# A change to a kernel

A Trainium2 kernel in raw Bass. Each change is traced through the code before it is run; then its result is given, and at the end why.

## The inputs

From the reference program:

~~~python
D_MODEL = 1024
BATCH = 1
SEQ = 512
DEPTH = 1
EPS = 1e-6
NEG = -1e30
A_HEADS = 8
A_KV_HEADS = 2
A_HEAD_DIM = 64
WINDOW = 128
BLOCK = 128
N_BUCKETS = 32
MAX_DISTANCE = 128
B_HEADS = 8
Q_LORA = 384
KV_LORA = 256
NOPE_DIM = 64
ROPE_DIM = 32
V_DIM = 64
ROPE_THETA = 10000.0
A_WIDTH = A_HEADS * A_HEAD_DIM
B_WIDTH = B_HEADS * V_DIM
MIX_WIDTH = A_WIDTH + B_WIDTH
IN_SPLITS = (A_WIDTH, A_KV_HEADS * A_HEAD_DIM, A_KV_HEADS * A_HEAD_DIM, Q_LORA, KV_LORA, ROPE_DIM)
IN_WIDTH = sum(IN_SPLITS)
N_EXPERTS = 16
EXPERT_FF = 1024
CAPACITY_FACTOR = 2
GRID_W = 64
CTX_LEN = 256
N_MIXERS = 2
A_HEADS_2 = 4
A_DK = 128
A_DV = 256
N_DIR = 2
CHUNK = 64
D_FF = 2816
A_PROJ = 2 * A_HEADS_2 * A_DK + A_HEADS_2 * A_DV + D_MODEL + 2 * N_DIR * A_HEADS_2
N_A = sum(1 for i in range(DEPTH) if i % N_MIXERS == 0)
N_B = DEPTH - N_A
_drawn_inputs = setup_inputs
def setup_inputs(seed=0):
    out = dict(first_inputs(seed))
    for name, value in second_inputs(seed + 1).items():
        if name != "x":
            out[name + "_2"] = value
    return out
def setup_inputs(seed=0):
    import zlib
    import numpy as np
    out = dict(_drawn_inputs(seed))
    spreads = {}
    factors = {'a_sink': 8.0,
     'b_mod_2': 3.183,
     'g_mix_2': 3.853,
     'g_ffn_2': 5.35,
     'a_head_gain_2': 8.0,
     'f_b_conv_2': 8.0}
    for name, (base, spread) in spreads.items():
        noise = np.random.default_rng([zlib.crc32(name.encode()), seed]).standard_normal(out[name].shape)
        drawn = base * np.exp(spread * noise) if base else spread * noise
        out[name] = __import__('jax').numpy.asarray(drawn.astype(out[name].dtype))
    for name, factor in factors.items():
        out[name] = (out[name] * factor).astype(out[name].dtype)
    return out
~~~

## The kernel

This version passes the check below. Parts that the changes do not touch are left out, as marked.

~~~python
from contextlib import ExitStack
import math
import numpy as np
import concourse.bass as bass
from concourse import mybir
F32 = mybir.dt.float32
F32R = mybir.dt.float32r
ALU = mybir.AluOpType
ACT = mybir.ActivationFunctionType
AX = mybir.AxisListType
P = 128
S = 512
D = 1024
NT = S // P
KD = D // P
HALF = 512
# ... lines 17 to 21 left out
ZCH = 480
# ... lines 23 to 27 left out
CTXN = 256
NCT = CTXN // P
# ... lines 30 to 33 left out
SLOT = 2048
RINGN = 16
NCHUNK = 24 * PAIRS
RING = 0
W_IN, W_QB, W_KVB, W_O = 0, 11520, 13824, 16384
XR = 24576
PERS = 28672
T16 = 33280
Z = 37376
QKV = 43136
SPARE = 51328
WORDS = 53190
SHARED = {
    "pe_front": "pe_ln1 pe_vec pe_bvec pe_vec2 pe_xT pe_z pe_T",
    "pe_window": "pe_As pe_At pe_Ao pe_mod",
    "pe_latent": "pe_qb pe_kv pe_mc pe_bT pe_Bs pe_Bt pe_Bo pe_on",
    "pe_route": "pe_wo pe_h2T pe_lg pe_affT pe_posT",
# ... lines 51 to 54 left out
    "pe_mlstm": "pe_kr pe_rg pe_mb pe_Ms pe_St pe_Mo pe_yT pe_w2",
    "pe_ffn": "pe_hF pe_up pe_dn",
# ... lines 57 to 63 stand in the diff
    "act_ffn": "cv1 cs gh whi hh fin_a",
    "pool_mlstm": "vone kp dmm qs yo",
    "pool_ffn": "hl gl_lo",
    "dve_stats": "rs1e rs1 stA stA_e stA_r stC_e stC_r st2r st2e st2i rO1 rO3 rs2e rs2 rs3e rs3 rsAe rsA rsMe rsM rs4e rs4 rs5h rs5e rs5",
# ... lines 68 to 74 stand in the diff
    "act_ctx": "ssqc rscs xc hcT vc",
    "pe_ctx": "pe_hcT pe_vc",
# ... lines 77 to 90 left out
    def inc(self, name, key=0, by=1):
        shared = SEM_OF.get(name, name)
        self.count[shared] = self.count.get(shared, 0) + by
        self.here[name, key] = self.count[shared]
        return self.sem(name), by
    def at(self, name, key=0):
        return self.sem(name), self.value(name, key)
# ... lines 98 to 123 left out
def program(nc, I, out, known):
# ... lines 125 to 129 left out
    with ctx:
        M = Marks(nc, ctx, known)
        inc, at = M.inc, M.at
        base = -(-nc.sbuf_base // 32) * 32
        SB = ctx.enter_context(nc.sbuf_tensor("sb", [P, WORDS], F32))
        def place(name, off, n, dtype):
            return nc.alloc_sbuf_tensor_at(name, [P, n], dtype, offset=base + 4 * off)
        R_LOW = place("r_low", 0, 12288, F32R)
        R_MID = place("r_mid", 12288, 12288, F32R)
        R_TOP = place("r_top", T16, 9728, F32R)
# ... lines 140 to 144 left out
        def sb(off, *shape):
            n = int(np.prod(shape))
            v = SB[:, off:off + n]
            if len(shape) == 2:
                return v.rearrange("p (a b) -> p a b", a=shape[0])
            if len(shape) == 3:
                return v.rearrange("p (a b c) -> p a b c", a=shape[0], b=shape[1])
            return v
        def view(v, *shape):
            return v.rearrange("p (a b) -> p a b", a=shape[0])
        def bank(b, n=HALF):
            return PS[:, b * HALF:b * HALF + n]
# ... lines 157 to 170 left out
        ssq, rs = small(16), small(16)
        st = small(NT, 13)
        st2 = small(3, NT, 8)
        mxA, negA, sumA, esA = small(32), small(32), small(32), small(32)
        negB, sumB = small(32), small(32)
        mc = small(2, 48)
# ... lines 177 to 195 left out
        R_MOD = place("r_mod", MODROW, 3 * HALF, F32R)
        assert where[0] <= T16, where[0] - T16
        hot, outside, bvec = modrow[:, 0, :], modrow[:, 1, :], modrow[:, 2, :]
# ... lines 199 to 205 stand in the diff
        xT_lo = [place(f"r_xlo{k}", QKV + k * S, S, F32R) for k in range(KD)]
        junk = sb(QKV + 7168, D)
        zsq = sb(XR, NT, QKW)
        zqk = sb(Z, NT, QKW)
        zr = sb(Z + NT * QKW, NT, ZR)
        cqT = sb(Z, 5, S)
        qTa = sb(QKV, 4, S)
        kz = sb(QKV + 2048, 2, S)
# ... lines 214 to 220 stand in the diff
        pB = [sb(o, S) for o in (SPARE, SPARE + S, SPARE + 2 * S, Z + 4096)]
        pT = [[sb(XR + 2048 * g + 1024 * e, NT, 256) for e in range(2)] for g in range(2)]
        sqB = [sb(XR + 2560, 1280), sb(XR + 1024, 1280)]
        rope_t = sb(XR, 4 * 128)
        qkT_hi, qkT_lo = ([[place(f"r_{part}{j}{h}", o + 1024 * n + 512 * j, S, F32R)[0:BW, :] for j in range(2)]
                           for h, o in enumerate((Z, Z + 2048, RING + 6 * SLOT, RING + 7 * SLOT))] for n, part in enumerate(("bh", "bl")))
# ... lines 227 to 229 left out
        rO = mxA[:, 0:8]
        h2 = sb(Z, NT, D)
        h2T = sb(QKV + 4096, 2, KD, P)
        g2row = sb(QKV + 6144, D)
        junk2 = sb(SPARE + 512, D)
# ... lines 235 to 237 left out
        SLOT_AT = [RING + SLOT * n for n in range(12)] + [T16, T16 + SLOT]
# ... lines 239 to 246 left out
        yehi = place("r_yehi", YEHI, D, F32R)
        yelo = place("r_yelo", YE, D, F32R)
        ye = sb(YE, D)
        xe = place("x_rows", YEHI, D, F32)
        actT = [sb(Z + 4096, 4, P), sb(Z + 5120, 4, P)]
        GT = place("r_gt", SPARE, S, F32R)
        sil = act = sb(SPARE + 512, S)
        onehot = view(place("r_onehot", SPARE + 1024, NT * P, F32R)[:, :], NT)
# ... lines 255 to 258 left out
        kr = sb(MODROW, MH, NT, MDK)
        krc = sb(SPARE, NCT, MH * MDK)
# ... lines 261 to 267 stand in the diff
        Mn_lo = place("r_mnl", QKV + 6656, S, F32R)[0:36, :]
        ident_r = place("r_id", QKV + 7680, 40, F32R)[0:36, :]
        refs = sb(QKV + 7936, 7, 36)[0:36, :, :]
        gates = sb(Z, 5, ALLN)
        osig = sb(Z, NT, D)
        xs = sb(T16, NT, D)
        ym = sb(T16, NT, D)
        decay = [sb(QKV + 4096, 2, S), sb(QKV, 2, S)]
        qs = [sb(QKV + 5120, 2, S), sb(QKV + 1024, 2, S)]
        kp = [sb(o, 2 * 5, MDK).rearrange("p (d t) c -> p d t c", d=2) for o in (Z + 4096, QKV + 2048)]
        def state_at(h, d, i):
            n = 4 * d + i
            if n == 7:
                return sb(SPARE + 1024 + MDX * (h % 2), MDX)
# ... lines 282 to 352 left out
        bank_of = {}
        EXPERT_ORDER = [("g", 0), ("u", 0), ("g", 1), ("u", 1), ("y", 0), ("y", 1)]
        @block.tensor
        def _(pe):
            owner = {}
            turn = [0]
            def claim(b, *freed_by):
                for m in owner.get(b, ()):
                    pe.wait_ge(*at(*m))
                owner[b] = freed_by
                return b
# ... lines 364 to 368 left out
            def split_product(o, a_hi, a_lo, b_hi, b_lo, first, last):
                pe.matmul(o, a_hi, b_hi, start=first, stop=False)
                pe.matmul(o, a_hi, b_lo, start=False, stop=False)
                return pe.matmul(o, a_lo, b_hi, start=False, stop=last)
# ... lines 373 to 394 left out
            for half in range(2):
# ... lines 396 to 398 left out
                for k in range(KD):
# ... lines 400 to 412 left out
                    for i in range(6):
# ... lines 414 to 416 left out
                        tok, col = slice(t * P, (t + 1) * P), slice(c * ZCH, (c + 1) * ZCH)
# ... lines 418 to 520 left out
            def first_heads():
# ... lines 522 to 524 left out
                for t in range(NT):
                    if t == NT - 1:
                        mod_half(14)
                    pe.wait_ge(*at("qk", t))
# ... lines 529 to 534 left out
            def b_scores(u):
                h, n = b_unit(u)
                if u % 2 == 0:
                    pe.wait_ge(*at("ql_b", h))
                    pe.wait_ge(*at("kl_b", h))
# ... lines 540 to 542 left out
                split_product(bank(x), q_hi[:, c], q_lo[:, c], k_hi, k_lo, True, True).then_inc(*inc("pe_Bs", u))
            def b_values(g):
                x = fixed(7, ("Bo", g), ("oTb", g))
                for kk in range(NT):
                    for e in range(2):
                        if kk == 0:
                            pe.wait_ge(*at("ptB", 4 * g + 2 * e + 1))
# ... lines 550 to 553 left out
            def out_squares(i):
                x = fixed(7 if i else 4, ("on", i), ("rO1", i))
                pe.wait_ge(*(at("sumG", 7) if i else at("sumA", 3)))
                for t in range(NT):
                    mm = pe.matmul(bank(x)[:, t:t + 1], sumO[:, i, t * P:(t + 1) * P], ones[:, 0:1], start=True, stop=True)
                mm.then_inc(*inc("pe_on", i))
            pe.wait_ge(*at("kr_ready"))
# ... lines 561 to 565 left out
            for u in range(32):
                if u < 29:
                    b_scores(u + 3)
                x = fixed(3 + u % 2, ("Bt", u), ("ptB", u))
                pe.wait_ge(*at("Bp", u))
# ... lines 571 to 578 left out
                    b_values(u // 4 - 1)
            b_values(7)
# ... lines 581 to 589 stand in the diff
                    pe.wait_ge(*at("xc", tt))
                for k in range(KD):
                    if k % 2 == 0:
                        x = nb(("hcT", k // 2), ("hcT", k + 1), banks=7)
                    for tt in range(NCT):
# ... lines 595 to 598 left out
            def turn_affinities():
                x2 = nb("affT", ("affT", 0), banks=7)
                pe.wait_ge(*at("aff"))
# ... lines 602 to 611 stand in the diff
                        mm = pe.matmul(bank(bank_of["vc", tt]), hcT[:, k, tt * P:(tt + 1) * P], w_vc[:, k, :],
                                       start=(k == 0), stop=(k == KD - 1))
                        if k == KD // 2 - 1 and tt == NCT - 1:
# ... lines 615 to 621 stand in the diff
                    x = nb(("h2T", t, kh), ("h2T_" + "da"[kh], t), banks=7)
                    pe.wait_ge(*at("h2", (t, kh)))
                    for k in range(4):
                        tr = pe.transpose(bank(x)[:, k * P:(k + 1) * P], h2[:, t, (4 * kh + k) * P:(4 * kh + k + 1) * P], ident)
                    tr.then_inc(*inc("pe_h2T", (t, kh)))
            def logits(t):
                pe.wait_ge(*at("h2T_d", t))
                pe.wait_ge(*at("h2T_a", t))
                for k in range(KD):
                    mm = pe.matmul(PS[:, 7 * HALF + 16 * t:7 * HALF + 16 * (t + 1)], h2T[:, t % 2, k, :], wr[:, k, :],
# ... lines 632 to 655 stand in the diff
            for t in range(NT):
                tr = pe.transpose(bank(x)[:, t * 16:(t + 1) * 16], posr.bitcast(F32)[:, t * P:(t + 1) * P], ident[0:16, 0:16])
            tr.then_inc(*inc("pe_posT"))
            def gather(i):
                pe.wait_ge(*at("x_onehot", i))
                for hf in range(2):
                    claim(6 + hf, ("x_xe_" + "da"[hf], i))
                    for t in range(NT):
# ... lines 664 to 666 left out
                        for part in (h2hi, h2lo):
                            mm = pe.matmul(bank(6 + hf), onehot[:, t, :], part[t][:, hf * HALF:(hf + 1) * HALF],
                                           start=(t == 0 and part is h2hi), stop=(t == NT - 1 and part is h2lo))
# ... lines 670 to 1043 left out
        def _(eng):
            act_ = nc.scalar.activation
            def copy(o, i_, scale=1.0, bias=0.0):
                return act_(o, i_, ACT.Identity, bias=bias, scale=scale)
# ... lines 1048 to 1097 left out
            for t in range(NT):
# ... lines 1099 to 1101 left out
                copy(zr[:, t, 0:2 * ZCH - QKW], b[:, QKW - ZCH:ZCH], scale=rs[:, t:t + 1]).then_inc(*inc("z_a", (t, 1)))
# ... lines 1103 to 1130 left out
            def a_exp(b, parts):
                for i in parts:
# ... lines 1133 to 1136 left out
                    act_(t_, t_, ACT.Exp, bias=negA[:, x:x + 1], accum_out=sumA[:, x:x + 1]).then_inc(*inc("Ae", (b, i)))
# ... lines 1138 to 1147 left out
            for b in range(8):
# ... lines 1149 to 1158 left out
                if g == 0 and n >= 2:
                    eng.wait_ge(*at("sumA", n - 2))
# ... lines 1161 to 1166 left out
            eng.wait_ge(*at("krr"))
            eng.wait_ge(*at("As", (7, 3)))
            copy(kb.rearrange("p t (h w) -> p t h w", w=BW)[:, :, :, NOPE:BW],
                 zr[:, :, 768:800].unsqueeze(2).broadcast_to([P, NT, BH, ROPE])).then_inc(*inc("kr_ready"))
            for t in range(NT):
                s_ = sqB[t % 2]
                eng.wait_ge(*at("pe_qb", (t, 0)))
                copy(qb[:, t, 0:384], bank(bank_of["qb", t, 0], 384)).then_inc(*inc("qb_a", t))
                eng.wait_ge(*at("qb_d", t))
                eng.wait_ge(*at("qb_a", t))
# ... lines 1177 to 1182 left out
                copy(vb[:, t, 0:256].rearrange("p (h w) -> p h w", w=VD), src[:, :, NOPE:P]).then_inc(*inc("kv_a", t))
                eng.wait_ge(*at("kv_d", t))
                eng.wait_ge(*at("kv_a", t))
# ... lines 1186 to 1189 left out
            def b_q(h):
                if h >= 4:
                    eng.wait_ge(*at("pe_Bs", 8 * (h // 2 - 2) + 7))
                for j, (name, col) in enumerate((("qh", qcolB[0:BW, :]), ("kh", col2[0:BW, C_BKN:C_BKN + 1]))):
                    eng.wait_ge(*at("pe_bT", (h, j)))
                    x = bank_of["bT", h, j]
                    copy(qkT_hi[h % 4][j], PS[0:BW, x * HALF:(x + 1) * HALF], scale=col).then_inc(*inc(name, h))
            def b_exp(u):
                if u >= 4:
                    eng.wait_ge(*at("pe_Bt", u - 4))
                eng.wait_ge(*at("negB", u))
                act_(pB[u % 4], bank(bank_of["Bs", u]), ACT.Exp, bias=negB[:, u:u + 1],
                     accum_out=sumB[:, u:u + 1]).then_inc(*inc("Be", u))
            def b_out(g):
                eng.wait_ge(*at("pe_Bo", g))
                if g >= 4:
                    eng.wait_ge(*at("sumG", g - 2))
                act_(sqG[:, g % 2, :] if g >= 2 else sumO[:, 1, 256 * g:256 * g + 256], bank(bank_of["Bo", g], 256),
# ... lines 1208 to 1213 stand in the diff
                eng.wait_ge(*at("pe_mod", 15))
                copy(modrow[:, r, :], bank(5 + r)).then_inc(*inc("modrow", r))
            b_exp(0)
            b_exp(1)
            for u in range(32):
# ... lines 1219 to 1224 left out
                copy(pT[g % 2][j // 2][:, :, j % 2 * P:(j % 2 + 1) * P],
                     bank(bank_of["Bt", u]).rearrange("p (k q) -> p k q", k=NT)).then_inc(*inc("ptB", u))
                if u % 8 in (1, 4) and u < 24:
# ... lines 1228 to 1234 stand in the diff
                eng.wait_ge(*at("pe_h2T", (t, 1)))
                if t >= 2:
                    eng.wait_ge(*at("pe_lg", t - 2))
                copy(h2T[:, t % 2, 4:8, :], bank(bank_of["h2T", t, 1]).rearrange("p (k q) -> p k q", k=4)).then_inc(*inc("h2T_a", t))
                copy(h2hi[t][:, :], h2[:, t, :]).then_inc(*inc("h2hi", t))
            for t in range(NT):
                if t == NT - 1:
                    for k in range(KD):
                        eng.wait_ge(*at("pe_hcT", k // 2))
# ... lines 1244 to 1251 stand in the diff
                for hf in range(2):
                    eng.wait_ge(*at("x1", (t, 1, hf)))
                    act_(junk2[:, hf * HALF:(hf + 1) * HALF], x_res[:, t, hf * HALF:(hf + 1) * HALF], ACT.Square,
# ... lines 1255 to 1260 stand in the diff
                        if tt:
                            eng.wait_ge(*at("ssqc", tt - 1))
                        act_(sb(SLOT_AT[7], D), xc[tt], ACT.Square, accum_out=ssq[:, 12 + tt:13 + tt]).then_inc(*inc("ssqc", tt))
                if t == 1:
                    eng.wait_ge(*at("rsc"))
                    for tt in range(NCT):
                        copy(xc[tt], xc[tt], scale=rs[:, 12 + tt:13 + tt]).then_inc(*inc("xc", tt))
            h2_evac(3)
            eng.wait_ge(*at("lgm"))
# ... lines 1270 to 1272 left out
            for tt in range(NCT):
                eng.wait_ge(*at("pe_vc", tt))
# ... lines 1275 to 1316 left out
            for t in range(NT):
# ... lines 1318 to 1320 left out
                act_(sb(T16, D), x_res[:, t, :], ACT.Square, accum_out=ssq[:, 8 + t:9 + t]).then_inc(*inc("ssq3", t))
                if t == 1:
                    eng.wait_ge(*at("rs3", 0))
                    copy(xn[:, 0, :], x_res[:, 0, :], scale=rs[:, 8:9]).then_inc(*inc("xn_a", 0))
                eng.wait_ge(*at("rs3e", t))
                act_(rs[:, 8 + t:9 + t], rs[:, 8 + t:9 + t], ACT.Sqrt).then_inc(*inc("rs3s", t))
            eng.wait_ge(*at("rs3", NT - 1))
            copy(xn[:, NT - 1, HALF:D], x_res[:, NT - 1, HALF:D], scale=rs[:, 11:12]).then_inc(*inc("xn_a", NT - 1))
            def h_cols(k):
                eng.wait_ge(*at("pe_hT", k))
                act_(hT_x[k], bank(bank_of["hT", k]), ACT.Identity, scale=gs1[:, k:k + 1], bias=mc[:, 0, k:k + 1]).then_inc(*inc("hT_a", k))
# ... lines 1332 to 1541 left out
        def _(eng):
            ve = nc.vector
            def mean_eps(o, i_, n):
                return ve.tensor_scalar(o, i_, 1.0 / n, EPS, ALU.mult, ALU.add)
# ... lines 1546 to 1608 left out
            ve.tensor_tensor(kr, kr, st[:, :, 12:13].broadcast_to([P, NT, ROPE]), ALU.mult).then_inc(*inc("kr0"))
# ... lines 1610 to 1615 left out
            def a_soft1(b):
# ... lines 1617 to 1631 left out
                ve.tensor_tensor(esA[:, x], sink[:, 4 * g:4 * g + 4], negA[:, x], ALU.add).then_inc(*inc("esA0", b))
            def sum_a(n):
                eng.wait_ge(*at("sqA", 2 * n + 1))
                ve.tensor_reduce(sumO[:, 0, n * P:(n + 1) * P], sqA[:, n % 2, :, :].rearrange("p k q -> p q k"), AX.X,
                                 ALU.add).then_inc(*inc("sumA", n))
            eng.wait_ge(*at("bias_in"))
            a_soft1(0)
            for b in range(8):
# ... lines 1640 to 1644 left out
                ve.tensor_tensor(esA[:, x], esA[:, x], sumA[:, x], ALU.add).then_inc(*inc("Aden", b))
                eng.wait_ge(*at("Aden", b))
                ve.reciprocal(esA[:, x], esA[:, x]).then_inc(*inc("Arec", b))
# ... lines 1648 to 1660 left out
            eng.wait_ge(*at("kr0"))
            rotate(ve, rope_t, kr[:, :, 0:16], kr[:, :, 16:32], [tabk[:, j, :, :] for j in range(4)], (NT, 16), "krr", 0).then_inc(*inc("krr"))
            sum_a(3)
            def l_queries(t):
                eng.wait_ge(*at("pe_qb", (t, 1)))
                ve.tensor_copy(qb[:, t, 384:768], bank(bank_of["qb", t, 1], 384)).then_inc(*inc("qb_d", t))
# ... lines 1667 to 1671 left out
            def l_keys(t):
# ... lines 1673 to 1675 left out
                ve.tensor_copy(vb[:, t, 256:512].rearrange("p (h w) -> p h w", w=VD), src[:, :, NOPE:P]).then_inc(*inc("kv_d", t))
            def l_key_sums(t):
                eng.wait_ge(*at("sqBk", t))
                ve.tensor_reduce(st2[:, 1, t, :], sqB[t % 2][:, 768:1280].rearrange("p (h w) -> p h w", w=NOPE), AX.X,
                                 ALU.add).then_inc(*inc("st2r", t))
                eng.wait_ge(*at("st2r", t))
                mean_eps(st2[:, 0:2, t, :], st2[:, 0:2, t, :], NOPE)
                mean_eps(st2[:, 2, t, :], st2[:, 2, t, :], ROPE).then_inc(*inc("st2e", t))
            def l_norm(t):
                eng.wait_ge(*at("st2s", t))
                ve.reciprocal(st2[:, :, t, :], st2[:, :, t, :]).then_inc(*inc("st2i", t))
# ... lines 1687 to 1690 left out
                a.then_inc(*inc("qkn", t))
            def l_rotate(t):
                q3 = qb[:, t, :].rearrange("p (h w) -> p h w", w=BW)
                eng.wait_ge(*at("qkn", t))
                rotate(ve, rope_t, q3[:, :, NOPE:NOPE + 16], q3[:, :, NOPE + 16:BW],
                       [tabq[:, j, t, :].unsqueeze(1).broadcast_to([P, BH, 16]) for j in range(4)], (BH, 16), "qrr", t).then_inc(*inc("qk", t))
# ... lines 1697 to 1707 left out
            def mod_cols():
                for r in range(3):
                    eng.wait_ge(*at("pe_mc", r))
                    src = bank(bank_of["mc", r]).rearrange("p (q j w) -> p j q w", q=4, j=4)
                    for v in range(2):
                        a = ve.tensor_tensor(mc[:, v, 16 * r:16 * r + 16].rearrange("p (j q) -> p j q", j=4), src[:, :, :, v],
                                             col1[:, C_BMOD + 16 * r:C_BMOD + 16 * r + 16].rearrange("p (j q) -> p j q", j=4), ALU.add)
                    a.then_inc(*inc("mc", r))
                eng.wait_ge(*at("mc", 2))
                for o, sc, g in ((gs1, mc[:, 0, 8:16], C_GMIX), (gsc, mc[:, 1, 8:16], C_GMIX), (gs2, mc[:, 0, 32:40], C_GFFN)):
                    a = ve.scalar_tensor_tensor(o, sc, 1.0, col1[:, g:g + 8], ALU.add, ALU.mult)
                a.then_inc(*inc("gcols"))
            def b_rest(h):
                for j, (name, col) in enumerate((("q", qcolB[0:BW, :]), ("k", col2[0:BW, C_BKN:C_BKN + 1]))):
                    eng.wait_ge(*at(name + "h", h))
                    x = bank_of["bT", h, j]
                    ve.scalar_tensor_tensor(qkT_lo[h % 4][j], PS[0:BW, x * HALF:(x + 1) * HALF], col,
                                            qkT_hi[h % 4][j].bitcast(F32), ALU.mult, ALU.subtract).then_inc(*inc(name + "l_b", h))
# ... lines 1726 to 1731 stand in the diff
                if g >= 4:
                    eng.wait_ge(*at("sumG", g - 2))
                ve.tensor_tensor(o, o, sqG[:, g % 2, :], ALU.add).then_inc(*inc("sumG", g))
# ... lines 1735 to 1737 left out
            mean_eps(rO[:, 0:4], bank(bank_of["on", 0], 4), HALF).then_inc(*inc("rO1", 0))
            def b_normalise(u):
                eng.wait_ge(*at("Be", u))
                ve.reciprocal(sumB[:, u:u + 1], sumB[:, u:u + 1]).then_inc(*inc("Brec", u))
                eng.wait_ge(*at("Brec", u))
                ve.tensor_scalar(pB[u % 4], pB[u % 4], sumB[:, u:u + 1], None, ALU.mult).then_inc(*inc("Bp", u))
# ... lines 1744 to 1746 left out
            for u in range(32):
# ... lines 1748 to 1752 left out
                    b_rest(u // 8 * 2 + u % 8 // 5 + 2)
                if u >= 16 and u % 4 == 0:
# ... lines 1755 to 1762 stand in the diff
            ve.reciprocal(rO, rO).then_inc(*inc("rO3"))
            eng.wait_ge(*at("rO3"))
            eng.wait_ge(*at("x_again"))
            eng.wait_ge(*at("g2_in"))
            def h2_evac(t):
                eng.wait_ge(*at("pe_h2T", (t, 0)))
                if t >= 2:
                    eng.wait_ge(*at("pe_lg", t - 2))
                ve.tensor_copy(h2T[:, t % 2, 0:4, :], bank(bank_of["h2T", t, 0]).rearrange("p (k q) -> p k q", k=4)).then_inc(*inc("h2T_d", t))
            def h2_rest(t):
# ... lines 1773 to 1800 stand in the diff
                eng.wait_ge(*at("rs2s", t))
                ve.reciprocal(rs[:, c], rs[:, c]).then_inc(*inc("rs2", t))
                eng.wait_ge(*at("rs2", t))
# ... lines 1804 to 1809 stand in the diff
            ve.tensor_reduce(sm4[:, 0:4], lgt, AX.X, ALU.max).then_inc(*inc("lgx"))
            eng.wait_ge(*at("lgx"))
            ve.tensor_tensor(tmp64, lgt, sm4[:, 0:4].unsqueeze(2).broadcast_to([P, NT, 16]), ALU.subtract).then_inc(*inc("lgm"))
            eng.wait_ge(*at("lge"))
            ve.tensor_reduce(sm4[:, 4:8], tmp64, AX.X, ALU.add).then_inc(*inc("lgs"))
            eng.wait_ge(*at("lgs"))
            ve.reciprocal(sm4[:, 4:8], sm4[:, 4:8]).then_inc(*inc("lgr"))
            eng.wait_ge(*at("lgr"))
            ve.tensor_tensor(aff, tmp64, sm4[:, 4:8].unsqueeze(2).broadcast_to([P, NT, 16]), ALU.mult).then_inc(*inc("aff"))
            h2_rest(3)
# ... lines 1820 to 1829 left out
            ve.tensor_tensor_scan(scan16, ones[0:16, 0:1].broadcast_to([16, S]), sel, 0.0, ALU.mult, ALU.add).then_inc(*inc("slots"))
# ... lines 1831 to 1865 left out
            def add_rows(i, n):
# ... lines 1867 to 1869 left out
                ve.tensor_tensor(o, o, bank(scatter_bank(i, n)), ALU.add).then_inc(*inc("x_add", (i, n)))
# ... lines 1871 to 1873 left out
            for i in range(PAIRS):
# ... lines 1875 to 1892 left out
                for hf in range(2):
                    s_ = slice(hf * HALF, (hf + 1) * HALF)
                    eng.wait_ge(*at("x_yhi", (i, hf)))
                    ve.scalar_tensor_tensor(yelo[:, s_], ye[:, s_], gcol[:, i % 2:i % 2 + 1], yehi[:, s_].bitcast(F32),
                                            ALU.mult, ALU.subtract).then_inc(*inc("x_ylo", (i, hf)))
            def rest_of_wg():
                eng.wait_ge(*at("wg_hi"))
                ve.tensor_tensor(wg_lo, wg, wg_hi.bitcast(F32), ALU.subtract).then_inc(*inc("wg_lo"))
                ve.memset(gsel, 0.0).then_inc(*inc("gsel0"))
                eng.wait_ge(*at("gsel0"))
                ve.tensor_reduce(gsel.rearrange("p (q c) -> p q c", c=32)[:, :, 0:4],
                                 ident[0:32, 0:32].rearrange("p (j q c) -> p q c j", j=2, q=4), AX.X, ALU.add).then_inc(*inc("gsel"))
            def rs3_mean(t):
                eng.wait_ge(*at("ssq3", t))
                mean_eps(rs[:, 8 + t:9 + t], ssq[:, 8 + t:9 + t], D).then_inc(*inc("rs3e", t))
            def xn_rows(t):
                eng.wait_ge(*at("rs3s", t))
                ve.reciprocal(rs[:, 8 + t:9 + t], rs[:, 8 + t:9 + t]).then_inc(*inc("rs3", t))
# ... lines 1911 to 1914 left out
                ve.tensor_scalar(xn[:, t, 0:n], x_res[:, t, 0:n], rs[:, 8 + t:9 + t], None, ALU.mult).then_inc(*inc("xs", t))
            def rest_of_proj(n):
                eng.wait_ge(*at("phi", n))
                ve.tensor_tensor(p_lo(n), p_raw(n), p_hi(n).bitcast(F32), ALU.subtract).then_inc(*inc("plo", n))
# ... lines 1919 to 1971 left out
                ve.tensor_tensor_scan(TM, CC, CC, 0.0, ALU.max, ALU.max).then_inc(*inc("mm"))
# ... lines 1973 to 2215 left out
        def _(eng):
# ... lines 2217 to 2243 left out
            eng.wait_ge(*at("vc", NCT - 1))
# ... lines 2245 to 2247 left out
            eng.tensor_tensor(p_lo(0), p_raw(0), p_hi(0).bitcast(F32), ALU.subtract).then_inc(*inc("plo0"))
            for k in range(0, KD, 2):
                eng.wait_ge(*at("hT_h", k))
                eng.tensor_tensor(hT_lo[k], hT_x[k], hT_hi[k].bitcast(F32), ALU.subtract).then_inc(*inc("hT_l", k))
            for k in range(0, KD, 2):
                eng.wait_ge(*at("hcT_h", k))
                eng.tensor_tensor(hcT_lo[k], hcT_x[k], hcT_hi[k].bitcast(F32), ALU.subtract).then_inc(*inc("hcT_l", k))
# ... lines 2255 to 2258 left out
            def m_scaled_keys(h):
                if h >= 2:
                    eng.wait_ge(*at("pe_St", (h - 2, 1, 3)))
                for d in range(2):
                    eng.tensor_tensor(kp[h % 2][:, d, 0:NCT, :], krc[:, :, h * MDK:(h + 1) * MDK],
                                      acol[:, 0:NCT, d, h:h + 1].broadcast_to([P, NCT, MDK]), ALU.mult)
                    eng.tensor_tensor(kp[h % 2][:, d, NCT:5, :], kr[:, h, d:d + 3, :],
                                      acol[:, NCT + d:5 + d, d, h:h + 1].broadcast_to([P, 3, MDK]), ALU.mult).then_inc(*inc("kp", (h, d)))
# ... lines 2267 to 2293 left out
            for a in range(2):
                cols = slice(256 * a, 256 * a + 256)
                for k in range(0, KD, 2):
                    eng.wait_ge(*at("hh", (a, k)))
                    eng.tensor_tensor(hF_lo[k][:, cols], hF_x[k][:, cols], hF_hi[k][:, cols].bitcast(F32), ALU.subtract).then_inc(*inc("hl", (a, k)))
            for f in range(NF):
                eng.wait_ge(*at("gh", f))
                eng.tensor_tensor(g_lo(f), conv[:, f % 3, :], g_hi(f).bitcast(F32), ALU.subtract).then_inc(*inc("gl_lo", f))
        @block.sync
        def _(sp):
            sp.dma_start(SB[:, PERS:PERS + P + CAP + 1 + 128], I["const_a"]).then_inc(*inc("const_in", 0, 16))
            xv = I["x"].rearrange("a (t p) d -> p (a t) d", p=P)
            for t in range(NT):
                sp.dma_start(x_res[:, t, :], xv[:, t, :]).then_inc(*inc(f"x_in{t}", 0, 16))
# ... lines 2308 to 2318 left out
            for m in range(16):
# ... lines 2320 to 2323 left out
                if m >= 5:
                    sp.wait_ge(*at("pe_mod", m - 5))
                sp.dma_start(w_mod[m % 5], wm[:, m // 2, (m % 2) * 3072:(m % 2 + 1) * 3072]).then_inc(*inc(f"w_mod{m % 5}", m, 16))
            sp.wait_ge(*at("pe_mod", 14))
            sp.dma_start(w_o, I["w_o"].rearrange("a (k p) n -> p (a k) n", p=P)).then_inc(*inc("w_o", 0, 16))
            experts = [I[n].rearrange("a e (c p j) f -> (a e) c p (j f)", p=P, j=4) for n in ("w_gate", "w_up", "w_down")]
            def expert_load(c):
                kind, e = EXPERT_ORDER[c % 24 // 4]
                s = c % RINGN
                rows = experts["guy".index(kind)][c // 24 * 2 + e, c % 4 // 2]
                if c >= RINGN:
                    sp.wait_ge(*at("x_used", c + 1 - RINGN))
                if RING_AT[s + 1] == RING_AT[s] + SLOT:
                    sp.dma_start(sb(RING_AT[s], 2 * SLOT), rows).then_inc(*inc(f"w_slot{s // 2}", c, 16))
# ... lines 2338 to 2346 stand in the diff
            for r, j4, i in GATE_AT:
                sp.dma_start(bmrow[32 * j4:32 * j4 + 1, r - 1, :], I["b_mod_2"][:, (4 * r + j4) * HALF:(4 * r + j4 + 1) * HALF]).then_inc(*inc("bmod_in", 0, 16))
# ... lines 2349 to 2370 stand in the diff
                expert_load(c)
            ow = I["a_w_out_2"].rearrange("a (k p) n -> p (a k) n", p=P)
# ... lines 2373 to 2376 left out
            def piece(n):
                dst = view(w_raw(n - 8), KD)
# ... lines 2379 to 2384 left out
                else:
                    f0 = 4 * PIECES[n - 8][1]
                    nf = min(4, NF - f0)
                    sp.dma_start(view(w_raw(n - 8), 4)[:, 0:nf, :], dwn[:, f0:f0 + nf, :]).then_inc(*inc(f"big{n % 3}", n, 16))
            dwn = I["f_w_down_2"].rearrange("a (f p) n -> p (a f) n", p=P)
            for n, (kind, j) in enumerate(PROJ):
# ... lines 2391 to 2395 left out
                sp.dma_start(view(p_raw(n), KD), aw[:, :, lo:lo + 256]).then_inc(*inc(f"proj{n % 3}", n, 16))
# ... lines 2397 to 2401 left out
            for i in range(2):
                sp.dma_start(view(wo2_raw[i], KD), ow[:, :, i * HALF:(i + 1) * HALF]).then_inc(*inc(f"w2_in{i}", 0, 16))
# ... lines 2404 to 2412 left out
            for t in range(NT):
# ... lines 2414 to 2417 left out
                sp.dma_start(ov[:, t, lo:D], x_res[:, t, lo:D]).then_inc(*inc("out", 0, 16))
# ... lines 2419 to 2438 left out
~~~

## The check

Each version is built for the chip and then run in the instruction-level simulator with its race detector on. The run must end, and the outputs must be finite and agree with the reference within bounds. A version can fail by a data race, a semaphore race, a deadlock, NaN or inf, wrong values, a read of memory that it has not written, or a refusal by the build. The simulator fills memory that was never written with NaN and refuses most reads of bytes that still belong to an earlier tile.

## Change 1, to the kernel above

~~~diff
--- before.py
+++ after.py
@@ -57,7 +57,7 @@
     "act_stats": "ssq1 rs1s sqBq sqBk st2s sqA sqG rO2 ssq2 rs2s ssq3 rs3s rsAs rsMs ssq4 rs4s ssq5 rs5s",
     "act_front": "warm csil xT_h wi_h z_a zsqA zsqC stA_s stC_s zc qT_a kz",
     "act_window": "Ae Aes ptA_a oTa modrow",
-    "act_latent": "qb_a kv_a kr_ready qh kh Be ptB oTb",
+    "act_latent": "woh oTh qb_a kv_a kr_ready qh kh Be ptB oTb",
     "act_router": "h2T_a h2hi lge affT",
     "act_proj": "xn_a hT_a gpl gpc hT_h hcT_h phi wg_hi gexp gln kl kc v_a kr acol floor osig",
     "act_mlstm": "cnh gb bb D C0 yf ym yn_a yT_h w2hi",
@@ -68,7 +68,7 @@
     "dve_setup": "csil0 ones cols0 cols cols2 bvec qcols",
     "dve_front": "xT_l wi_l z_d zqk qT_d cT",
     "dve_window": "As negA esA0 Aden Arec Ap ptA_d sumA",
-    "dve_latent": "qb_d kv_d kr0 krr_t krr qkn qrr_t qk mc gcols sumG ql_b kl_b negB Brec Bp",
+    "dve_latent": "wol oTl qb_d kv_d kr0 krr_t krr qkn qrr_t qk mc gcols sumG ql_b kl_b negB Brec Bp",
     "dve_router": "x1 rs2h h2 h2T_d h2lo lgx lgm lgs lgr aff topk sel slots pos posT",
     "pool_proj": "plo0 hT_l hcT_l g0",
     "dve_ctx": "rsce rsc",
@@ -199,7 +199,7 @@
         w_in, w_in_lo, w_in_hi = (view(v[:, 0:KD * 1440], KD) for v in (RAW, R_LOW, R_MID))
         w_qb = sb(W_QB, 3, 768)
         w_kvb = sb(W_KVB, 2, 1024)
-        w_o = sb(W_O, KD, D)
+        w_o = view(place("raw_o", W_O, KD * D, F32)[:, :], KD)
         w_mod = [sb(o, 3072) for o in (0, 3072, 6144, W_O, W_O + 3072)]
         x_res = sb(XR, NT, D)
         xT_hi = [place(f"r_xhi{k}", T16 + k * S, S, F32R) for k in range(KD)]
@@ -214,7 +214,11 @@
         bias = sb(QKV + 4096, AH, 384)
         pA = sb(XR, 8, 384)
         ptA = sb(T16 + 2048, 4, 384)
-        oT = sb(T16, KD, S)
+        oT = view(place("x_ot", T16, KD * S, F32)[:, :], KD)
+        wo_hi, wo_lo = view(R_LOW[:, 0:KD * D], KD), view(R_MID[:, 4096:4096 + KD * D], KD)
+        oT_hi = [R_LOW[:, 8192 + k * S:8192 + (k + 1) * S] for k in range(4)] \
+            + [place(f"r_oh{k}", o, S, F32R)[:, :] for k, o in enumerate((Z + 4096, Z + 4608, Z + 5120, SPARE))]
+        oT_lo = [R_TOP[:, k * S:(k + 1) * S] for k in range(KD)]
         qb = sb(QKV, NT, 768)
         kb = sb(QKV + 3072, NT, 768)
         vb = sb(QKV + 6144, NT, 512)
@@ -261,7 +265,7 @@
         xc = [sb(SLOT_AT[6], D), sb(SLOT_AT[6] + D, D)]
         hcT = sb(SLOT_AT[7], KD, CTXN)
         vc = sb(SLOT_AT[6], NCT, HALF)
-        w_vc = sb(SLOT_AT[10], KD, HALF)
+        w_vc = sb(SLOT_AT[0], KD, HALF)
         xn = sb(12288, NT, D)
         Mn = sb(QKV + 7168, S)[0:36, :]
         Mn_hi = place("r_mnh", QKV + 6144, S, F32R)[0:36, :]
@@ -581,9 +585,13 @@
             def out_product(t, part):
                 for hf in range(2):
                     x = nb(("wo", t, part, hf), ("x1", (t, part, hf)), banks=7)
+                    tok, col = slice(t * P, (t + 1) * P), slice(hf * HALF, (hf + 1) * HALF)
                     for k in range(4 * part, 4 * part + 4):
-                        mm = pe.matmul(bank(x), oT[:, k, t * P:(t + 1) * P], w_o[:, k, hf * HALF:(hf + 1) * HALF],
-                                       start=(k == 4 * part), stop=(k == 4 * part + 3))
+                        if t == 0 and hf == 0:
+                            pe.wait_ge(*at("wol", k))
+                            pe.wait_ge(*at("oTl", k))
+                        mm = split_product(bank(x), oT_hi[k][:, tok], oT_lo[k][:, tok], wo_hi[:, k, col], wo_lo[:, k, col],
+                                           k == 4 * part, k == 4 * part + 3)
                     mm.then_inc(*inc("pe_wo", (t, part, hf)))
             def turn_context():
                 for tt in range(NCT):
@@ -602,10 +610,10 @@
                 for t in range(NT):
                     tr = pe.transpose(PS[0:16, x2 * HALF + t * P:x2 * HALF + (t + 1) * P], aff[:, t, :], ident)
                 tr.then_inc(*inc("pe_affT"))
-            def context_values():
+            def context_values(ks):
                 pe.wait_ge(*at("w_vc"))
                 pe.wait_ge(*at("hcT", KD - 1))
-                for k in range(KD):
+                for k in ks:
                     for tt in range(NCT):
                         if k == 0:
                             nb(("vc", tt), ("vc", tt), banks=7)
@@ -615,7 +623,7 @@
                             mm.then_inc(*inc("pe_vc", "half"))
                         if k == KD - 1:
                             mm.then_inc(*inc("pe_vc", tt))
-                        if k == 0 and tt == 0:
+                        if k == 1 and tt == 0:
                             turn_affinities()
             def turn_h2(t):
                 for kh in range(2):
@@ -632,24 +640,24 @@
                                    start=(k == 0), stop=(k == KD - 1))
                 mm.then_inc(*inc("pe_lg", t))
             pe.wait_ge(*at("wr_in"))
-            pe.wait_ge(*at("w_o"))
+            for t in range(NT):
+                out_product(t, 0)
+                if t == 0:
+                    out_squares(1)
+            claim(7, ("lgm", 0))
             for t in range(NT):
                 if t == NT - 1:
                     turn_context()
-                out_product(t, 0)
-                if t == 0:
-                    out_squares(1)
-                    pe.wait_ge(*at("oTb", 7))
-                if t == 1:
-                    claim(7, ("lgm", 0))
+                out_product(t, 1)
                 if t:
                     turn_h2(t - 1)
-                out_product(t, 1)
-                if t:
-                    logits(t - 1)
+                if t > 1:
+                    logits(t - 2)
+            context_values(range(1))
             turn_h2(3)
+            logits(2)
             logits(3)
-            context_values()
+            context_values(range(1, KD))
             x = nb("posT", ("posT", 0), banks=7)
             keep_busy(x, 1)
             pe.wait_ge(*at("pos"))
@@ -1208,6 +1216,13 @@
                      ACT.Square).then_inc(*inc("sqG", g))
                 copy(oT[:, 4 + g // 2, g % 2 * 256:(g % 2 + 1) * 256], bank(bank_of["Bo", g], 256),
                      scale=col1[:, C_OB + g // 2:C_OB + g // 2 + 1]).then_inc(*inc("oTb", g))
+            def o_round(k):
+                if k < 4:
+                    eng.wait_ge(*at("sumA", 3))
+                copy(oT_hi[k], oT[:, k, :]).then_inc(*inc("oTh", k))
+            def wo_round(k):
+                eng.wait_ge(*at("w_o"))
+                copy(wo_hi[:, k, :], w_o[:, k, :]).then_inc(*inc("woh", k))
             b_q(0)
             b_q(1)
             for r in range(3):
@@ -1228,7 +1243,14 @@
                     b_q(u // 8 * 2 + u % 8 // 4 + 2)
                 if j == 2 and g:
                     b_out(g - 1)
+                if 7 <= u < 29 and u % 3 == 1:
+                    wo_round((u - 7) // 3)
+                if u in (8, 11, 14, 17):
+                    o_round((u - 8) // 3)
             b_out(7)
+            eng.wait_ge(*at("oTb", 7))
+            for k in range(4, KD):
+                o_round(k)
             eng.wait_ge(*at("rO1", 1))
             act_(rO, rO, ACT.Sqrt).then_inc(*inc("rO2"))
             def h2_evac(t):
@@ -1244,8 +1266,6 @@
                         o = k % 2 * CTXN
                         act_(hcT[:, k, :], bank(bank_of["hcT", k // 2])[:, o:o + CTXN], ACT.Identity, scale=gsc[:, k:k + 1],
                              bias=mc[:, 1, k:k + 1]).then_inc(*inc("hcT", k))
-                if t:
-                    h2_evac(t - 1)
                 if t == 1:
                     eng.wait_ge(*at("rsce"))
                     act_(rs[:, 12:14], rs[:, 12:14], ACT.Sqrt).then_inc(*inc("rscs"))
@@ -1255,6 +1275,8 @@
                          accum_out=ssq[:, 4 + 2 * t + hf:5 + 2 * t + hf]).then_inc(*inc("ssq2", (t, hf)))
                 eng.wait_ge(*at("rs2e", t))
                 act_(rs[:, 4 + t:5 + t], rs[:, 4 + t:5 + t], ACT.Sqrt).then_inc(*inc("rs2s", t))
+                if t:
+                    h2_evac(t - 1)
                 if t == 0:
                     eng.wait_ge(*at("xc_in"))
                     for tt in range(NCT):
@@ -1726,6 +1748,12 @@
             def b_max(u):
                 eng.wait_ge(*at("pe_Bs", u))
                 ve.tensor_reduce(negB[:, u:u + 1], bank(bank_of["Bs", u]), AX.X, ALU.max, negate=True).then_inc(*inc("negB", u))
+            def o_rest(k):
+                eng.wait_ge(*at("oTh", k))
+                ve.tensor_tensor(oT_lo[k], oT[:, k, :], oT_hi[k].bitcast(F32), ALU.subtract).then_inc(*inc("oTl", k))
+            def wo_rest(k):
+                eng.wait_ge(*at("woh", k))
+                ve.tensor_tensor(wo_lo[:, k, :], w_o[:, k, :], wo_hi[:, k, :].bitcast(F32), ALU.subtract).then_inc(*inc("wol", k))
             def sum_b(g):
                 o = sumO[:, 1, g % 2 * 256:(g % 2 + 1) * 256]
                 eng.wait_ge(*at("sqG", g))
@@ -1755,8 +1783,14 @@
                     sum_b(u // 4 - 2)
                 if u == 24:
                     mod_cols()
+                if u >= 9 and u % 3 == 0:
+                    wo_rest((u - 9) // 3)
+                if u in (10, 13, 16, 19):
+                    o_rest((u - 10) // 3)
             sum_b(6)
             sum_b(7)
+            for k in range(4, KD):
+                o_rest(k)
             eng.wait_ge(*at("pe_on", 1))
             mean_eps(rO[:, 4:8], bank(7, 4), HALF).then_inc(*inc("rO1", 1))
             eng.wait_ge(*at("rO2"))
@@ -1773,28 +1807,29 @@
                 eng.wait_ge(*at("pe_h2T", (t, 1)))
                 eng.wait_ge(*at("h2hi", t))
                 ve.tensor_tensor(h2lo[t][:, :], h2[:, t, :], h2hi[t][:, :].bitcast(F32), ALU.subtract).then_inc(*inc("h2lo", t))
+            def x1_add(t, part, hf):
+                o = x_res[:, t, hf * HALF:(hf + 1) * HALF]
+                if part:
+                    eng.wait_ge(*at("x1", (t, 0, hf)))
+                eng.wait_ge(*at("pe_wo", (t, part, hf)))
+                ve.scalar_tensor_tensor(o, bank(bank_of["wo", t, part, hf]), rO[:, 4 * part + t:4 * part + t + 1], o,
+                                        ALU.mult, ALU.add).then_inc(*inc("x1", (t, part, hf)))
+            for t in range(NT):
+                for hf in range(2):
+                    x1_add(t, 0, hf)
             for t in range(NT):
                 c = slice(4 + t, 5 + t)
-                for part in range(2):
-                    for hf in range(2):
-                        o = x_res[:, t, hf * HALF:(hf + 1) * HALF]
-                        if part:
-                            eng.wait_ge(*at("x1", (t, 0, hf)))
-                        eng.wait_ge(*at("pe_wo", (t, part, hf)))
-                        ve.scalar_tensor_tensor(o, bank(bank_of["wo", t, part, hf]), rO[:, 4 * part + t:4 * part + t + 1], o,
-                                                ALU.mult, ALU.add).then_inc(*inc("x1", (t, part, hf)))
-                        if part and hf == 0:
-                            eng.wait_ge(*at("ssq2", (t, 0)))
-                            mean_eps(rs[:, c], ssq[:, 4 + 2 * t:5 + 2 * t], D).then_inc(*inc("rs2h", t))
-                    if t and not part:
-                        h2_evac(t - 1)
-                        h2_rest(t - 1)
-                    if t == 1 and not part:
-                        eng.wait_ge(*at("ssqc", NCT - 1))
-                        mean_eps(rs[:, 12:14], ssq[:, 12:14], D).then_inc(*inc("rsce"))
-                    if t == 1 and part:
-                        eng.wait_ge(*at("rscs"))
-                        ve.reciprocal(rs[:, 12:14], rs[:, 12:14]).then_inc(*inc("rsc"))
+                if t == 1:
+                    eng.wait_ge(*at("ssqc", NCT - 1))
+                    mean_eps(rs[:, 12:14], ssq[:, 12:14], D).then_inc(*inc("rsce"))
+                for hf in range(2):
+                    x1_add(t, 1, hf)
+                    if hf == 0:
+                        eng.wait_ge(*at("ssq2", (t, 0)))
+                        mean_eps(rs[:, c], ssq[:, 4 + 2 * t:5 + 2 * t], D).then_inc(*inc("rs2h", t))
+                if t == 1:
+                    eng.wait_ge(*at("rscs"))
+                    ve.reciprocal(rs[:, 12:14], rs[:, 12:14]).then_inc(*inc("rsc"))
                 eng.wait_ge(*at("rs2h", t))
                 eng.wait_ge(*at("ssq2", (t, 1)))
                 ve.scalar_tensor_tensor(rs[:, c], ssq[:, 5 + 2 * t:6 + 2 * t], 1.0 / D, rs[:, c], ALU.mult, ALU.add).then_inc(*inc("rs2e", t))
@@ -1804,6 +1839,9 @@
                 for hf in range(2):
                     s_ = slice(hf * HALF, (hf + 1) * HALF)
                     ve.scalar_tensor_tensor(h2[:, t, s_], x_res[:, t, s_], rs[:, c], g2row[:, s_], ALU.mult, ALU.mult).then_inc(*inc("h2", (t, hf)))
+                if t:
+                    h2_evac(t - 1)
+                    h2_rest(t - 1)
             h2_evac(3)
             eng.wait_ge(*at("pe_lg", 3))
             lgt = bank(7, 64).rearrange("p (t e) -> p t e", t=NT)
@@ -2338,9 +2376,6 @@
                 else:
                     for i in range(2):
                         sp.dma_start(sb(RING_AT[s + i], SLOT), rows[:, i * SLOT:(i + 1) * SLOT]).then_inc(*inc(f"w_slot{s // 2}", c, 16))
-            sp.wait_ge(*at("pe_mod", 15))
-            for c in (6, 8):
-                expert_load(c)
             sp.wait_ge(*at("pe_Bo", 7))
             sp.dma_start(x_res, xv).then_inc(*inc("x_again", 0, 16))
             sp.dma_start(g2row, I["ln2_g"].broadcast_to([P, D])).then_inc(*inc("g2_in", 0, 16))
@@ -2349,22 +2384,24 @@
             sp.wait_ge(*at("pe_on", 1))
             for t in range(NCT):
                 sp.dma_start(xc[t], I["ctx_2"][0, t * P:(t + 1) * P, :]).then_inc(*inc("xc_in", 0, 16))
-            expert_load(10)
             aw = I["a_w_in_2"].rearrange("a (k p) n -> p (a k) n", p=P)
-            sp.wait_ge(*at("pe_wo", (3, 1, 1)))
+            sp.wait_ge(*at("pe_wo", (3, 0, 1)))
             sp.dma_start(w_vc, aw[:, :, 1024:1024 + HALF]).then_inc(*inc("w_vc", 0, 16))
             sp.dma_start(wg, I["a_w_in_2"].rearrange("a (k p) n -> p (a k) n", p=P)[:, :, 3072:3088]).then_inc(*inc("wg_in", 0, 16))
+            for c in (14, 10):
+                expert_load(c)
             sp.wait_ge(*at("gate_row"))
             for r, j4, i in GATE_AT:
                 sp.dma_start(gate_dram[i // 2:i // 2 + 1, (i % 2) * HALF:(i % 2 + 1) * HALF], modrow[32 * j4:32 * j4 + 1, r, :]).then_inc(*inc("gate_out", 0, 16))
-            for c in (14, 2):
+            sp.wait_ge(*at("pe_wo", (3, 1, 1)))
+            for c in (0, 2, 8):
                 expert_load(c)
             sp.wait_ge(*at("gate_out"))
             sp.wait_ge(*at("h2", (NT - 1, 1)))
             expert_load(4)
+            sp.wait_ge(*at("pe_vc", NCT - 1))
+            expert_load(6)
             sp.wait_ge(*at("hc_out"))
-            sp.wait_ge(*at("pe_vc", NCT - 1))
-            expert_load(0)
             sp.wait_ge(*at("vc_out"))
             expert_load(12)
             for c in range(RINGN, NCHUNK, 2):
~~~

### Trace

1. Hunks in order.
- `woh oTh` join semaphore `act_latent`; `wol oTl` join `dve_latent`.
- `w_o` becomes placed F32 `raw_o`, words 16384–24576.
- `oT` becomes placed F32 `x_ot` at T16. New F32R views: `wo_hi` words 0–8192; `wo_lo` 12288+4096 = 16384–24576; `oT_hi[0..3]` 8192–10240; `oT_hi[4..7]` at Z+4096, Z+4608, Z+5120, SPARE; `oT_lo` in place over `oT`.
- `w_vc` moves from `SLOT_AT[10]` to `SLOT_AT[0]`, words 0–4096.
- PE: `out_product` uses `split_product` and waits `wol`, `oTl`; `context_values(ks)` is split; the loop runs all of part 0, then part 1; waits on `w_o` and `oTb 7` are dropped.
- ACT: `o_round`, `wo_round` added; `h2_evac` moves after `rs2s`.
- DVE: `o_rest`, `wo_rest`, `x1_add`; the same reorder.
- SP: expert loads reordered; `w_vc` waits `pe_wo (3,0,1)`.

2. Legality. ACT writing F32R and DVE subtracting into F32R from a `bitcast(F32)` operand appear in `b_q` and `b_rest`; matmul operands are SBUF and outputs are one 512-column bank. `wo_rest` and `o_rest` write exactly over their first input, same offsets, element for element. No space is added: every placement lies below WORDS.

3. Index coverage. `wo_round`: u = 7, 10, …, 28 gives k = 0…7. `wo_rest`: u = 9, 12, …, 30 gives k = 0…7, each waiting `woh k`. `o_round` u = 8, 11, 14, 17 and `o_rest` u = 10, 13, 16, 19 give k = 0…3; k = 4…7 follow the loops. Can the loop cycle? DVE at u = 9 waits ACT's trip 7, which needs `Bp` marks DVE issued earlier. `w_o` depends on `pe_mod 14`, issued in `first_heads`. No cycle is visible.

4. Does `wo_hi` (0–8192) overwrite live data? `w_mod[0..2]` cover 0–9216; m = 15 uses `w_mod[0]`. ACT waits `pe_mod 15` in the `modrow` copies before `b_exp(0)`, so all mod reads are done. The `w_mod` loads there waited `pe_mod m-5`, after earlier users in the passing order.

5. Does `oT_hi[0..3]` (8192–10240) hit `w_qb`? W_QB = 11520, so no. `qkT` slots are at 12288 and 14336, clear. The expert loads 6 and 8 after `pe_mod 15` are removed; `RING_AT` is left out.

6. `o_round(k<4)` reads `oT[:, k]`, written by ACT's window copies, and waits `sumA 3`, which waited `sqA 7`. Whether `oTa` precedes that mark is in left-out lines. ACT waited on `act_window`/`act_latent` marks of its own since then (`kv_a`), and its queue is strict FIFO per the Trainium skill, "PSUM — Partial Sum Buffer". `sumA 3` closes the reads of `sqA`.

7. `oT_hi[4..6]` at Z+4096…Z+5632 and `oT_hi[7]` at SPARE. `pB[3]` is Z+4096 and `pB[0]` is SPARE. ACT writes them after `oTb 7`; `b_out(7)` waited `pe_Bo 7`, after every PE transpose of `pB`, which waited `Bp u`. That closes `pB`. `h2` is Z–Z+4096 and `junk2` begins at SPARE+512, both disjoint. Z+4608–Z+5632: `sqG` and `sumO` placements are left out. If `sqG` lay there, `o_round(5)` would meet `sum_b(7)`; the printed lines do not show it.

8. PE/DVE order, part 0. PE: `out_product(0,0)` waits `wol 0..3`, `oTl 0..3`, then `out_squares(1)` waits `sumG 7` and claims bank 7. DVE issues `sum_b(7)` before `o_rest(4..7)`, then `rO1 1`. Part 0 takes 8 banks from a rotation of 7; the eighth waits `x1 (0,0,0)`. DVE reaches that after `pe_on 1` (issued after t = 0), `rO2` (ACT, after `o_round(7)` and `rO1 1`), `x_again`. None depends on later PE work. `claim(7)` waits `rO1 1`, met.

9. Part 1. t = 0 waits `wol 4..7`, `oTl 4..7`, which replaces the dropped `oTb 7` through `oTh`. t = 1: `out_product(1,1)`, `turn_h2(0)` waits `h2 (0,kh)`. DVE t = 0 needs `ssq2`, `rs2s` from ACT t = 0: satisfied. DVE t = 1 waits `ssqc 1` first; ACT issues it at t = 0 after `xc_in` (SP after `pe_on 1`). ACT t = 1: `rsce`, `x1 (1,1,·)`, `rs2e 1`, `h2_evac(0)`, `rsc`. DVE gives `rsc` before `rs2e 1`. Consistent.

10. Bank rotation, numbering claims after part 0's 8: 9,10 wo0; 11,12 wo1; 13,14 h2T0; 15,16 wo2; 17,18 h2T1; 19–22 hcT; 23,24 wo3; 25,26 h2T2; 27,28 vc; 29,30 h2T3; 31 affT; 32 posT. Claim n waits for n−7. 20 waits `h2T_d 0` (DVE end of t = 1), 21 `h2T_a 0`, fine. 24 waits `h2T_d 1` (DVE end of t = 2, needs claim 17), 25 `h2T_a 1`, fine. 26 waits `hcT 1` (ACT start of t = 3, needs only `turn_context`). 27–29 wait `hcT` 3, 5, 7; 30 and 31 wait `x1 (3,1,·)`. 32 waits `h2T_d 2`: DVE end of t = 3, needing `pe_lg 0`, issued at t = 2. The vc banks are not reclaimed while open. `h2_evac(3)` waits `pe_lg 1`, issued at t = 3; `logits(2)`, `logits(3)` then proceed. `turn_context` waits `xc` from ACT t = 1. No cycle.

11. `w_vc` DMA into 0–4096 overwrites `wo_hi[:, 0:4]`. SP waits `pe_wo (3,0,1)`, the last part-0 matmul; the Trainium skill, "TensorE: Matmul & The Clock Gate", states matmuls complete in program order. Part 1 reads k = 4…7, words 4096–8192. Closed exactly.

12. Other slots. `xc` at `SLOT_AT[6]` 12288 and `hcT` at 14336 lie below `wo_lo`. Expert loads: chunks 0, 2, 8 wait `pe_wo (3,1,1)`. If `RING_AT` equalled `SLOT_AT`, chunk 0 would overwrite `w_vc` before `pe_vc`, and chunk 10 would overwrite `wo_lo[4..7]`. The old code loaded 6 and 8 while `w_o` and `qkT` at slots 6–11 were live, so `RING_AT` is a different map. Old chunk 0 waited `pe_vc` with `w_vc` at 20480; now chunk 6 does with `w_vc` at 0, agreeing with chunk 6 at 0–4096 (old: loaded after `pe_mod 15`) and chunk 0 at 20480. Chunk 8 then sits low, over `wo_hi[4..7]`, and waits the last product. Chunk 2 kept its wait; chunk 14 loses `pe_wo (3,1,1)` and loads with 10 after part 0. Their addresses are left out; 8192–10240 is free by then, `oT_lo[4..7]` and `wo_lo[4..7]` are not.

13. Semaphores. New marks are single-engine increments on ACT and DVE semaphores; DMA slot semaphores each carry one load in this stretch. `x1_add` part 1 waits its own part 0. The three-term split drops only lo×lo, a small error.

14. Weighing. No printed line yields a deadlock, unwritten read or illegal operand. The riskiest printed access is the `w_vc` DMA over `wo_hi`, closed by `sp.wait_ge(*at("pe_wo", (3, 0, 1)))`. Open points rest on left-out placements: chunk 14's early load, `sqG` against `oT_hi[5..6]`, and `oTa` against `o_round`; each would be a data race. The forecast is a pass, with a race the main alternative.

Verdict before the run: it passes the check (chance of passing: 62 in 100).

### Result

The version passed the check. It also gave the right result on a Trainium2 chip.

## Why change 1 passed

A near version read memory that it had not written, or went out of bounds:

~~~text
RuntimeError: Attempt to read data for sbuf tensor raw_o_79 (id: 37) accessed memory that's potentially conflicting with
  - sb (line 134, 
~~~

From that version to this one:

~~~diff
--- before.py
+++ after.py
@@ -200,5 +200,5 @@
         w_qb = sb(W_QB, 3, 768)
         w_kvb = sb(W_KVB, 2, 1024)
-        w_o = sb(W_O, KD, D)
+        w_o = view(place("raw_o", W_O, KD * D, F32)[:, :], KD)
         w_mod = [sb(o, 3072) for o in (0, 3072, 6144, W_O, W_O + 3072)]
         x_res = sb(XR, NT, D)
@@ -215,11 +215,9 @@
         pA = sb(XR, 8, 384)
         ptA = sb(T16 + 2048, 4, 384)
-        oT = sb(T16, KD, S)
+        oT = view(place("x_ot", T16, KD * S, F32)[:, :], KD)
         wo_hi, wo_lo = view(R_LOW[:, 0:KD * D], KD), view(R_MID[:, 4096:4096 + KD * D], KD)
         oT_hi = [R_LOW[:, 8192 + k * S:8192 + (k + 1) * S] for k in range(4)] \
             + [place(f"r_oh{k}", o, S, F32R)[:, :] for k, o in enumerate((Z + 4096, Z + 4608, Z + 5120, SPARE))]
         oT_lo = [R_TOP[:, k * S:(k + 1) * S] for k in range(KD)]
-        oT_x = view(place("x_ot", T16, KD * S, F32)[:, :], KD)
-        wo_raw = view(place("raw_o", W_O, KD * D, F32)[:, :], KD)
         qb = sb(QKV, NT, 768)
         kb = sb(QKV + 3072, NT, 768)
@@ -1222,8 +1220,8 @@
                 if k < 4:
                     eng.wait_ge(*at("sumA", 3))
-                copy(oT_hi[k], oT_x[:, k, :]).then_inc(*inc("oTh", k))
+                copy(oT_hi[k], oT[:, k, :]).then_inc(*inc("oTh", k))
             def wo_round(k):
                 eng.wait_ge(*at("w_o"))
-                copy(wo_hi[:, k, :], wo_raw[:, k, :]).then_inc(*inc("woh", k))
+                copy(wo_hi[:, k, :], w_o[:, k, :]).then_inc(*inc("woh", k))
             b_q(0)
             b_q(1)
@@ -1753,8 +1751,8 @@
             def o_rest(k):
                 eng.wait_ge(*at("oTh", k))
-                ve.tensor_tensor(oT_lo[k], oT_x[:, k, :], oT_hi[k].bitcast(F32), ALU.subtract).then_inc(*inc("oTl", k))
+                ve.tensor_tensor(oT_lo[k], oT[:, k, :], oT_hi[k].bitcast(F32), ALU.subtract).then_inc(*inc("oTl", k))
             def wo_rest(k):
                 eng.wait_ge(*at("woh", k))
-                ve.tensor_tensor(wo_lo[:, k, :], wo_raw[:, k, :], wo_hi[:, k, :].bitcast(F32), ALU.subtract).then_inc(*inc("wol", k))
+                ve.tensor_tensor(wo_lo[:, k, :], w_o[:, k, :], wo_hi[:, k, :].bitcast(F32), ALU.subtract).then_inc(*inc("wol", k))
             def sum_b(g):
                 o = sumO[:, 1, g % 2 * 256:(g % 2 + 1) * 256]
~~~

The weakest point was which tensor name owns the bytes of the output weights and of `oT`. The simulator refuses most reads of bytes that still belong to another tensor, a rule of the check that the message applies.

In the near version the load `sp.dma_start(w_o, I["w_o"]...)` wrote through `w_o = sb(W_O, KD, D)`, a view of `sb`. `wo_round` then read the same words, 16384 to 24576, as `wo_raw`, the placed tensor `raw_o`, which nothing had written. The message names that pair: a read of `raw_o_79` conflicting with `sb`.

The line `w_o = view(place("raw_o", W_O, KD * D, F32)[:, :], KD)` closes it. The DMA, `wo_round` and `wo_rest` now all use `raw_o`, and `wo_rest` alone hands each slice to `R_MID` as `wo_lo`, after `woh k`. In the kernel before the change, `sb(W_O, KD, D)` was safe because the DMA and the matmuls both went through `sb`.

`oT_x` had the same split, with `b_out` writing through `sb` and `o_round` reading `x_ot`. It would likely have been refused next (not run). The passing line `oT = view(place("x_ot", ...))` removes it. The near version used the same addresses and waits, so the refusal is the checker's; no run of that version on a chip is shown.

The trace in hindsight. No single step decided it. Steps 4, 8 to 10 and 11 closed the reorder and the `w_vc` overwrite, but no step asked under which name `w_o` and `oT` are written; step 1 only noted the placement.

The claim numbers of step 10 hold on a recount: claim 24 waits `h2T_d 1`, 25 waits `h2T_a 1`, 26 waits `hcT 1` and 32 waits `h2T_d 2`.

Steps 6, 7 and 12 rested on left-out lines, and step 12 inferred `RING_AT`. The pass settles the doubts on chunk 14, `sqG` and `oTa` for the simulated run.

To carry over. When a change adds a placed tensor over bytes that `sb` already covers, check that the instruction that writes those bytes uses the same tensor name as the first reader. Rebinding the existing name, as with `w_o` and `oT`, moves the writer along with the readers.
